# Second mixer: the low-rank gate product moves from a plain fp32 matmul to one stacked float32r matmul

A Trainium2 kernel in raw Bass, reviewed for correctness before it was run.

## The reference

~~~python
import math
import jax
import jax.numpy as jnp
from jax import lax
import numpy as np
import jax, jax.numpy as jnp
D_MODEL = 2048
BATCH = 1
SEQ = 256
DEPTH = 1
D_MIX = D_MODEL
D_POOL = D_MIX // 2
POOL_WINDOWS = (2, 4, 8, 16)
N_POOL_GROUPS = len(POOL_WINDOWS)
POOL_GROUP = D_POOL // N_POOL_GROUPS
D_ATTN = D_MIX - D_POOL
HEAD_DIM = 128
N_HEADS = D_ATTN // HEAD_DIM
IDX_HEADS = 16
IDX_DIM = 64
TOPK_MAX = 256
Q_BLOCK = 128
D_FF = 5632
CONV_WIDTH = 3
EPS = 1e-6
D_IN = D_POOL + 3 * D_ATTN + IDX_HEADS * IDX_DIM + IDX_DIM + IDX_HEADS
def rmsnorm(x, g):
    xf = x.astype(jnp.float32)
    y = xf * lax.rsqrt(jnp.mean(xf * xf, axis=-1, keepdims=True) + EPS)
    return (y * g.astype(jnp.float32)).astype(x.dtype)
def pool_mixer(u, pool_w, pool_scale):
    B, S, C = u.shape
    uf = u.astype(jnp.float32)
    csum = jnp.concatenate([jnp.zeros((B, 1, C), jnp.float32), jnp.cumsum(uf, axis=1)], axis=1)
    t = jnp.arange(S)
    outs = []
    for gi, w in enumerate(POOL_WINDOWS):
        lo = jnp.maximum(t + 1 - w, 0)
        cnt = (t + 1 - lo).astype(jnp.float32)[None, :, None]
        c_g = csum[:, :, gi * POOL_GROUP:(gi + 1) * POOL_GROUP]
        mean = (c_g[:, 1:] - c_g[:, lo]) / cnt
        outs.append(mean - uf[:, :, gi * POOL_GROUP:(gi + 1) * POOL_GROUP])
    d = jnp.stack(outs, axis=2).astype(u.dtype)
    y = jnp.einsum('bsgc,gcd->bsgd', d, pool_w).reshape(B, S, C)
    return y * pool_scale
def dsa_attention(q, k, v, q_idx, k_idx, w_idx):
    B, S, H, Dh = q.shape
    topk = min(TOPK_MAX, S // 4)
    n_blocks = S // Q_BLOCK
    key_pos = jnp.arange(S)
    scale = Dh ** -0.5
    neg = jnp.finfo(jnp.float32).min
    def one_block(blk):
        start = blk * Q_BLOCK
        qb = lax.dynamic_slice_in_dim(q, start, Q_BLOCK, axis=1)
        qib = lax.dynamic_slice_in_dim(q_idx, start, Q_BLOCK, axis=1)
        wb = lax.dynamic_slice_in_dim(w_idx, start, Q_BLOCK, axis=1)
        q_pos = start + jnp.arange(Q_BLOCK)
        rel = jax.nn.relu(jnp.einsum('bthd,bsd->bths', qib.astype(jnp.float32), k_idx.astype(jnp.float32)))
        iscore = jnp.einsum('bths,bth->bts', rel, wb.astype(jnp.float32))
        causal = key_pos[None, :] <= q_pos[:, None]
        iscore = jnp.where(causal[None], iscore, neg)
        _, sel = lax.top_k(iscore, topk)
        valid = sel <= q_pos[None, :, None]
        k_sel = jax.vmap(lambda kb, ib: kb[ib])(k, sel)
        v_sel = jax.vmap(lambda vb, ib: vb[ib])(v, sel)
        s = jnp.einsum('bthd,btjhd->bhtj', qb, k_sel).astype(jnp.float32) * scale
        s = jnp.where(valid[:, None], s, neg)
        p = jax.nn.softmax(s, axis=-1).astype(v.dtype)
        return jnp.einsum('bhtj,btjhd->bthd', p, v_sel)
    out = lax.map(one_block, jnp.arange(n_blocks, dtype=jnp.int32))
    return jnp.transpose(out, (1, 0, 2, 3, 4)).reshape(B, S, H * Dh)
def conv_ffn(h, w_up, conv_w, conv_b, w_down):
    B, S, _ = h.shape
    up = h @ w_up
    up_p = jnp.pad(up, ((0, 0), (CONV_WIDTH - 1, 0), (0, 0)))
    c = conv_b + sum(conv_w[j] * up_p[:, j:j + S] for j in range(CONV_WIDTH))
    gate, val = jnp.split(c, 2, axis=-1)
    return (jax.nn.silu(gate) * val) @ w_down
def first_inputs(seed: int = 0) -> dict:
    key = jax.random.key(seed)
    ks = jax.random.split(key, 14)
    f32 = jnp.float32
    nrm = lambda k, shape, s: jax.random.normal(k, shape, f32) * s
    return {
        "x": nrm(ks[0], (BATCH, SEQ, D_MODEL), 1.0),
        "attn_norm_g": 1.0 + nrm(ks[1], (D_MODEL,), 0.02),
        "w_in": nrm(ks[2], (D_MODEL, D_IN), D_MODEL ** -0.5),
        "pool_w": nrm(ks[3], (N_POOL_GROUPS, POOL_GROUP, POOL_GROUP), POOL_GROUP ** -0.5),
        "pool_scale": 1.0 + nrm(ks[4], (D_POOL,), 0.02),
        "q_norm_g": 1.0 + nrm(ks[5], (HEAD_DIM,), 0.02),
        "k_norm_g": 1.0 + nrm(ks[6], (HEAD_DIM,), 0.02),
        "w_out": nrm(ks[7], (D_MIX, D_MODEL), D_MIX ** -0.5),
        "ffn_norm_g": 1.0 + nrm(ks[8], (D_MODEL,), 0.02),
        "w_up": nrm(ks[9], (D_MODEL, 2 * D_FF), D_MODEL ** -0.5),
        "conv_w": nrm(ks[10], (CONV_WIDTH, 2 * D_FF), CONV_WIDTH ** -0.5),
        "conv_b": nrm(ks[11], (2 * D_FF,), 0.01),
        "w_down": nrm(ks[12], (D_FF, D_MODEL), D_FF ** -0.5),
    }
def first_block(x, attn_norm_g, w_in, pool_w, pool_scale, q_norm_g, k_norm_g, w_out,
              ffn_norm_g, w_up, conv_w, conv_b, w_down):
    B, S, _ = x.shape
    for _layer in range(DEPTH):
        h = rmsnorm(x, attn_norm_g)
        z = h @ w_in
        o = 0
        u_pool = z[..., o:o + D_POOL]; o += D_POOL
        q = z[..., o:o + D_ATTN].reshape(B, S, N_HEADS, HEAD_DIM); o += D_ATTN
        k = z[..., o:o + D_ATTN].reshape(B, S, N_HEADS, HEAD_DIM); o += D_ATTN
        v = z[..., o:o + D_ATTN].reshape(B, S, N_HEADS, HEAD_DIM); o += D_ATTN
        q_idx = z[..., o:o + IDX_HEADS * IDX_DIM].reshape(B, S, IDX_HEADS, IDX_DIM); o += IDX_HEADS * IDX_DIM
        k_idx = z[..., o:o + IDX_DIM]; o += IDX_DIM
        w_idx = z[..., o:o + IDX_HEADS] * (IDX_HEADS ** -0.5) * (IDX_DIM ** -0.5)
        q = rmsnorm(q, q_norm_g)
        k = rmsnorm(k, k_norm_g)
        y_pool = pool_mixer(u_pool, pool_w, pool_scale)
        y_attn = dsa_attention(q, k, v, q_idx, k_idx, w_idx)
        x = x + jnp.concatenate([y_pool, y_attn], axis=-1) @ w_out
        x = x + conv_ffn(rmsnorm(x, ffn_norm_g), w_up, conv_w, conv_b, w_down)
    return x
D_MIX_2 = D_MODEL
CONV_W = D_MIX_2 // 2
CONV_GROUPS = 16
GLA_HEADS = 4
GLA_DV = D_MIX_2 - CONV_W
HEAD_V = GLA_DV // GLA_HEADS
GLA_DK = GLA_DV // 2
HEAD_K = GLA_DK // GLA_HEADS
GATE_RANK = 16
GATE_TAU = 16
CHUNK = 64
CONV_K = 3
D_IN_2 = 3 * CONV_W + 2 * GLA_DK + 2 * GLA_DV + GATE_RANK
def rmsnorm_2(x, w):
    x32 = x.astype(jnp.float32)
    y = x32 * lax.rsqrt(jnp.mean(x32 * x32, axis=-1, keepdims=True) + EPS)
    return (y * w.astype(jnp.float32)).astype(x.dtype)
def causal_dwconv3(u, w):
    s = u.shape[1]
    up = jnp.pad(u, ((0, 0), (CONV_K - 1, 0), (0, 0)))
    return up[:, :s] * w[0] + up[:, 1:s + 1] * w[1] + up[:, 2:] * w[2]
def gla_chunked(q, k, v, log_a):
    bsz, s, h, dk = q.shape
    dv = v.shape[-1]
    nc = s // CHUNK
    def to_chunks(t):
        return t.reshape(bsz, nc, CHUNK, h, t.shape[-1]).transpose(1, 0, 3, 2, 4).astype(jnp.float32)
    mask = jnp.tril(jnp.ones((CHUNK, CHUNK), dtype=bool))[None, None, :, :, None]
    def step(state, inp):
        qc, kc, vc, gc = inp
        b = jnp.cumsum(gc, axis=2)
        diff = b[:, :, :, None, :] - b[:, :, None, :, :]
        decay = jnp.exp(jnp.where(mask, diff, -jnp.inf))
        scores = jnp.einsum('bhid,bhjd,bhijd->bhij', qc, kc, decay)
        o = jnp.einsum('bhij,bhje->bhie', scores, vc) + jnp.einsum('bhid,bhde->bhie', qc * jnp.exp(b), state)
        b_last = b[:, :, -1:, :]
        state = jnp.exp(b_last[:, :, 0, :])[..., None] * state + jnp.einsum(
            'bhjd,bhje->bhde', kc * jnp.exp(b_last - b), vc)
        return state, o
    state0 = jnp.zeros((bsz, h, dk, dv), jnp.float32)
    _, o = lax.scan(step, state0, (to_chunks(q), to_chunks(k), to_chunks(v), to_chunks(log_a)))
    return o.transpose(1, 0, 3, 2, 4).reshape(bsz, s, h, dv)
def hybrid_mixer(h, w_in, conv_w, gate_w2, gate_b, gla_norm_w, w_out):
    bsz, s, _ = h.shape
    proj = h @ w_in
    splits = np.cumsum([CONV_W, CONV_W, CONV_W, GLA_DK, GLA_DK, GLA_DV, GLA_DV])
    cb, cc, cx, q, k, v, r, a_lr = jnp.split(proj, splits, axis=-1)
    y_conv = cb * causal_dwconv3(cc * cx, conv_w)
    log_a = jax.nn.log_sigmoid((a_lr @ gate_w2 + gate_b).astype(jnp.float32)) / GATE_TAU
    q = q.reshape(bsz, s, GLA_HEADS, HEAD_K) * (HEAD_K ** -0.5)
    k = k.reshape(bsz, s, GLA_HEADS, HEAD_K)
    v = v.reshape(bsz, s, GLA_HEADS, HEAD_V)
    log_a = log_a.reshape(bsz, s, GLA_HEADS, HEAD_K)
    o = gla_chunked(q, k, v, log_a).astype(h.dtype)
    o = rmsnorm_2(o, gla_norm_w) * jax.nn.silu(r.reshape(bsz, s, GLA_HEADS, HEAD_V))
    y_gla = o.reshape(bsz, s, GLA_DV)
    return jnp.concatenate([y_conv, y_gla], axis=-1) @ w_out
def conv_ffn_2(h, w_up, ffn_conv_w, w_down):
    u = causal_dwconv3(h @ w_up, ffn_conv_w)
    g, val = jnp.split(u, 2, axis=-1)
    return (jax.nn.silu(g) * val) @ w_down
def second_inputs(seed: int = 0) -> dict:
    key = jax.random.key(seed)
    ks = jax.random.split(key, 20)
    n = jax.random.normal
    f = jnp.float32
    L = DEPTH
    return {
        "x": n(ks[0], (BATCH, SEQ, D_MODEL), f),
        "c": n(ks[1], (BATCH, D_MODEL), f),
        "w_mod": n(ks[2], (L, D_MODEL, 6 * D_MODEL), f) * (0.5 * D_MODEL ** -0.5),
        "b_mod": 0.01 * n(ks[3], (L, 6 * D_MODEL), f),
        "mix_pre_w": 1.0 + 0.05 * n(ks[4], (L, D_MODEL), f),
        "mix_post_w": 1.0 + 0.05 * n(ks[5], (L, D_MODEL), f),
        "w_in": n(ks[6], (L, D_MODEL, D_IN_2), f) * D_MODEL ** -0.5,
        "conv_w": n(ks[7], (L, CONV_K, CONV_W), f) * CONV_K ** -0.5,
        "gate_w2": n(ks[8], (L, GATE_RANK, GLA_DK), f) * GATE_RANK ** -0.5,
        "gate_b": 0.01 * n(ks[9], (L, GLA_DK), f),
        "gla_norm_w": 1.0 + 0.05 * n(ks[10], (L, HEAD_V), f),
        "w_out": n(ks[11], (L, D_MIX_2, D_MODEL), f) * D_MIX_2 ** -0.5,
        "ffn_pre_w": 1.0 + 0.05 * n(ks[12], (L, D_MODEL), f),
        "ffn_post_w": 1.0 + 0.05 * n(ks[13], (L, D_MODEL), f),
        "w_up": n(ks[14], (L, D_MODEL, 2 * D_FF), f) * D_MODEL ** -0.5,
        "ffn_conv_w": n(ks[15], (L, CONV_K, 2 * D_FF), f) * CONV_K ** -0.5,
        "w_down": n(ks[16], (L, D_FF, D_MODEL), f) * D_FF ** -0.5,
    }
def second_block(x, c, w_mod, b_mod, mix_pre_w, mix_post_w, w_in, conv_w, gate_w2, gate_b, gla_norm_w,
              w_out, ffn_pre_w, ffn_post_w, w_up, ffn_conv_w, w_down):
    c_act = jax.nn.silu(c)
    for l in range(DEPTH):
        mod = (c_act @ w_mod[l] + b_mod[l])[:, None, :]
        sh_m, sc_m, g_m, sh_f, sc_f, g_f = jnp.split(mod, 6, axis=-1)
        h = rmsnorm_2(x, mix_pre_w[l]) * (1 + sc_m) + sh_m
        y = hybrid_mixer(h, w_in[l], conv_w[l], gate_w2[l], gate_b[l], gla_norm_w[l], w_out[l])
        x = x + g_m * rmsnorm_2(y, mix_post_w[l])
        h = rmsnorm_2(x, ffn_pre_w[l]) * (1 + sc_f) + sh_f
        y = conv_ffn_2(h, w_up[l], ffn_conv_w[l], w_down[l])
        x = x + g_f * rmsnorm_2(y, ffn_post_w[l])
    return x
def setup_inputs(seed=0):
    out = dict(first_inputs(seed))
    for name, value in second_inputs(seed + 1).items():
        if name != "x":
            out[name + "_2"] = value
    return out
def reference(
    x, attn_norm_g, w_in, pool_w, pool_scale, q_norm_g, k_norm_g, w_out, ffn_norm_g, w_up,
    conv_w, conv_b, w_down, c_2, w_mod_2, b_mod_2, mix_pre_w_2, mix_post_w_2, w_in_2, conv_w_2,
    gate_w2_2, gate_b_2, gla_norm_w_2, w_out_2, ffn_pre_w_2, ffn_post_w_2, w_up_2, ffn_conv_w_2,
    w_down_2,
):
    x = first_block(
        x, attn_norm_g, w_in, pool_w, pool_scale, q_norm_g, k_norm_g, w_out, ffn_norm_g, w_up,
        conv_w, conv_b, w_down,
    )
    return second_block(
        x, c_2, w_mod_2, b_mod_2, mix_pre_w_2, mix_post_w_2, w_in_2, conv_w_2, gate_w2_2,
        gate_b_2, gla_norm_w_2, w_out_2, ffn_pre_w_2, ffn_post_w_2, w_up_2, ffn_conv_w_2,
        w_down_2,
    )
_drawn_inputs = setup_inputs
def setup_inputs(seed=0):
    import zlib
    import numpy as np
    out = dict(_drawn_inputs(seed))
    spreads = {}
    factors = {'pool_scale': 4.679,
     'q_norm_g': 8.0,
     'k_norm_g': 8.0,
     'ffn_norm_g': 4.056,
     'conv_b': 8.0,
     'b_mod_2': 4.57,
     'mix_pre_w_2': 13.27,
     'mix_post_w_2': 40.816,
     'gate_w2_2': 2.964,
     'gate_b_2': 200.0,
     'gla_norm_w_2': 200.0,
     'ffn_pre_w_2': 20.405,
     'ffn_post_w_2': 42.136}
    for name, (base, spread) in spreads.items():
        noise = np.random.default_rng([zlib.crc32(name.encode()), seed]).standard_normal(out[name].shape)
        drawn = base * np.exp(spread * noise) if base else spread * noise
        out[name] = jnp.asarray(drawn.astype(out[name].dtype))
    for name, factor in factors.items():
        out[name] = (out[name] * factor).astype(out[name].dtype)
    return out
~~~

## The kernel before

This version passed the check below.

Parts that the change does not touch are left out, as marked.

~~~python
from contextlib import ExitStack
import numpy as np
import concourse.bass as bass
from concourse import mybir
F32 = mybir.dt.float32
F32R = mybir.dt.float32r
ALU = mybir.AluOpType
ACT = mybir.ActivationFunctionType
AX_X = mybir.AxisListType.X
P = 128
D = 2048
S = 256
TT = S // P
KT = D // P
F = 5632
FT = F // P
EPS = 1e-6
NEG = float(np.finfo(np.float32).min)
HEADS = 8
HD = 128
IDX_HEADS = 16
IDX_DIM = 64
TOPK = S // 4
WINDOWS = (2, 4, 8, 16)
GLA_HEADS = 4
GLA_DV = 256
CHUNK = 64
NCHUNK = S // CHUNK
GATE_RANK = 16
GATE_TAU = 16
LEVELS = (128, 64, 32, 16, 8, 4, 2, 1)
BLOCK = 512
KC = 4
CHUNK_EL = KC * BLOCK
HALF = CHUNK_EL // 2
RAW_SLOTS = 4
HL_SLOTS = 4
BLOCK_CHUNKS = KT // KC
UNIT_OPS = 4
IDX_REST = IDX_DIM + IDX_HEADS
# ... lines 41 to 44 left out
C_ID, C_ONE, C_LVL, C_RST, C_TRI, C_INV = 0, 128, 256, 256 + 768, 256 + 768 + 256, 256 + 768 + 384
C_N = C_INV + 64
A_ATTN, A_FFN, A_PSC, A_MPRE, A_FPRE, A_MPOST, A_GB, A_QG, A_KG, A_GLA, A_CW = 0, 16, 32, 40, 56, 72, 88, 92, 93, 94, 96
A_ROWS = 120
B_MOD, B_FPOST, B_ROWS = 0, 96, 112
CONV_ROWS = 2 * FT
N_FIRST, N_SECOND = 2, 20
DOWN_BODY = 8
# ... lines 53 to 71 left out
WITH_UNIT = "ggggmgmgmggm"
UP_WITH_UNIT = "ggmgmg" * 2
DOWN_WITH_UNIT = "gmgmgmgmgggg"
STREAM = (
# ... lines 76 to 109 left out
ORDER, PH = plan()
RAW_OF = {m: n for n, (kind, m) in enumerate(ORDER) if kind == "g"}
RAW_OF_MOD = {k: n for n, (kind, k) in enumerate(ORDER) if kind == "m"}
# ... lines 113 to 119 left out
def two_blocks(nc, consts, x_in, out, w):
    with ExitStack() as ctx:
        def sb(name, shape, dt=F32):
            return ctx.enter_context(nc.sbuf_tensor(name, shape, dt))
        sems = {}
        def sem(name):
            if name not in sems:
                sems[name] = ctx.enter_context(nc.semaphore(name))
# ... lines 128 to 139 left out
        REGION = 23200
        with nc.sbuf_tensor("region", [P, REGION], F32) as region:
            pass
        region_r = sb("region_r", [P, REGION], F32R)
        ps = ctx.enter_context(nc.psum_tensor("ps", [P, 4096], F32))
        def reg(at, n):
            return region[:, at:at + n]
        def main(g):
            return ps[:, 1024 * g:1024 * (g + 1)]
        SIDE = 2048
        def side(b, n=512):
            return ps[:, SIDE + 512 * b:SIDE + 512 * b + n]
        def quad(g):
            return ps[:, 2048 * g:2048 * (g + 1)]
        def turn_bank(p, k):
            if p in (1, 3):
# ... lines 156 to 169 left out
        SS, MS, SD, RSTD = 0, 8, 16, 24
        MOD_SUM, SCALE_M, SCALE_F = 32, 48, 64
        QK_SS, QK_SD = 80, 112
        MX, NMX, RSUM, RINV = 144, 152, 160, 168
        E_LAST = 176
        O_SS, O_SD = 192, 200
        P_SS, P_SD, P_RSTD = 264, 272, 276
        GP = 216
        WIDX = 232
        SPARE = 284
        N_SS, E_SS, LAST = 288, 320, 328
        EPS_AT = 287
# ... lines 182 to 185 left out
        def zw(b):
            return region[:, 1024 * b:1024 * b + 2048].rearrange("p (f s) -> p f s", f=8)
        pool_w = reg(12288, 2048).rearrange("p (g c d) -> p g c d", g=4, c=2)
        kT = reg(14336, 2048).rearrange("p (h s) -> p h s", h=HEADS)
        qT = reg(16384, 2048).rearrange("p (h s) -> p h s", h=HEADS)
        widxT = region[0:IDX_HEADS, 22176:22176 + S]
        kidxT = reg(22432, 256)
        rest1 = reg(18432, KT * IDX_REST)
        relu_buf = reg(18432, 1024).rearrange("p (b j s) -> p b j s", b=2, j=2)
        sc_buf = reg(18432, 2048).rearrange("p (b n) -> p b n", b=2)
        iscore = reg(20512, 512).rearrange("p (t s) -> p t s", t=TT)
        work = reg(21024, 512).rearrange("p (t s) -> p t s", t=TT)
        top8 = reg(21536, 128).rearrange("p (n e) -> p n e", e=8)
        notsel = reg(21664, 512).rearrange("p (t s) -> p t s", t=TT)
        win = [reg(22176 + 512 * n, 512).rearrange("p (f s) -> p f s", f=2) for n in range(2)]
        pT = [reg(512 * u, 512) if u < 4 else reg(20512 + 512 * (u - 4), 512) for u in range(6)]
        dT = zw(2)
        yT_attn = zw(4)
        yT_pool = zw(6)
        A1, A2, A3, A4, A5, A6 = (12288 + 1024 * n for n in range(6))
        def head_tok(at):
            return reg(at, 1024).rearrange("p (h s) -> p h s", h=GLA_HEADS)
        q_last = reg(18432, 1536).rearrange("p (n s) -> p n s", n=8)
        cross = reg(19968, 512).rearrange("p (h s) -> p h s", h=GLA_HEADS)
        rest2 = reg(20992, KT * GATE_RANK)
        a_lrT = region[0:GATE_RANK, 20224:20224 + S]
        gate_w2 = region[0:GATE_RANK, 20480:20480 + 512]
        o_gla = reg(A2, 2048).rearrange("p (t h e) -> p t h e", t=TT, h=GLA_HEADS)
        yT_gla = zw(0)
        cc, cx, cb = zw(6), zw(8), zw(10)
        yT_conv = cb
        q_lvl_at = (A2, A2 + 512) * (len(LEVELS) // 2)
        g = reg(0, FT * S).rearrange("p (f s) -> p f s", f=FT)
        c_gate = reg(11264, 1024).rearrange("p (f s) -> p f s", f=4)
        c_val = reg(12288, 1024).rearrange("p (f s) -> p f s", f=4)
        up_low = [reg(13312 + 1024 * b, 1024).rearrange("p (f s) -> p f s", f=4) for b in range(2)]
        up_sum = [reg(15360 + 1024 * b, 1024).rearrange("p (f s) -> p f s", f=4) for b in range(2)]
        y = reg(12288, 4096).rearrange("p (t d) -> p t d", t=TT)
        g_row = reg(18432, 2048)
        a_raw = region_r[:, 10240:18432].rearrange("p (k l s) -> p k l s", k=KT, l=2)
        xt_up = reg(18432, 4096).rearrange("p (k s) -> p k s", k=KT)
        a_raw_up = region_r[:, 2048:10240].rearrange("p (k l s) -> p k l s", k=KT, l=2)
        rstd_row = (reg(20512, S), reg(22528, S))
        rstd_diag = [reg(at, S).rearrange("p (t s) -> p t s", t=TT) for at in (20768, 22784)]
        a_first = region_r[:, 20992:22016].rearrange("p (k l s) -> p k l s", k=2, l=2)
        rows = nc.dram_tensor("gate_rows", (2, D), F32).ap()
        def attention_unit(u):
            return (0, 4 * u, 4, P) if u < 2 else (1, 2 * (u - 2), 2, S)
        N_UNITS = 6
        def pool_bank(e):
            return side(3) if e % 2 == 0 else main(0)[:, BLOCK * (e // 2):BLOCK * (e // 2 + 1)]
        ATTEND = ((0, 0, 0, 4), (1, 0, 1, 5), (0, 1, 0, 5), (1, 1, 2, 6))
# ... lines 238 to 245 left out
        RUNS = {
# ... lines 247 to 253 left out
        K_ORDER = {name: (0, 1, 2, 3) for name in RUNS}
        K_ORDER["out2"] = (2, 3, 0, 1)
        FILL = {"in1": 0, "out1": 2, "up1": 3, "in2": 5, "out2": 6, "up2": 7}
        SCALED = ((0, 1, 2), (3, 4, 5), (6, 7))
# ... lines 258 to 261 left out
        HALVED_LOW = {"in1": 10240, "in2": 22016}
# ... lines 263 to 275 left out
        REST = {"in1": rest1, "in2": rest2}
        BEFORE_DOWN = {"down1": PH["up1"].pairs[-1], "down2": PH["up2"].pairs[-1]}
# ... lines 278 to 281 left out
        def _(sp):
# ... lines 283 to 385 left out
            sp.wait_ge(sem("pv_done"), 4)
            sp.dma_start(gate_w2, w["gate_w2_2"]).then_inc(sem("gate_loaded"), 16)
            load_rest("in2", w["w_in_2"], IN2_REST, GATE_RANK)
            down("down1", w["w_down"])
# ... lines 390 to 400 left out
        def _(act):
# ... lines 402 to 666 left out
            def rectify(n):
                K = P * (n // 8 + 1)
# ... lines 669 to 679 left out
            def soft_exp(u):
                t, h0, nh, K = attention_unit(u)
                s = sc_buf[:, u % 2, 0:nh * K]
                act.wait_ge(sem("sm_ready"), u + 1)
                nc.scalar.activation(s, s, ACT.Exp, scale=HD ** -0.5).then_inc(sem("p_exp"), 1)
            def probs_out(u):
                act.wait_ge(sem("p_turned"), u + 1)
# ... lines 687 to 788 left out
            up("up1", 0, scale_up)
            down("down1", 0, "up1")
            load_table(2)
            for t in range(TT):
                for n in range(4):
                    act.wait_ge(sem("x2_new"), 4 * t + n + 1)
                    square_of_x(2, t, n, slice(BLOCK * n, BLOCK * (n + 1)))
                deviation(2, t)
                lead("in2", range(t, t + 1))
            act.wait_ge(sem("scales_ready"), 1)
            norm(2, "in2", sm(SCALE_M, KT), modc[:, 0:KT])
            xg, ta = head_tok(A1), head_tok(A2)
            r_gate = reg(4096, 2048)
            def row_out(q):
                act.wait_ge(sem("gains_ready"), q + 1)
                with nc.allow_non_contiguous_dma(reason="a vector from columns to a row"):
                    act.dma_start(rows[q].rearrange("(k p) -> p k", p=P), sm(GP, KT)).then_inc(sem("row_out"), 16)
            def row_in(q):
                act.wait_ge(sem("row_out"), 16 * (q + 1))
                act.dma_start(g_row, rows[q].rearrange("(o d) -> o d", o=1).partition_broadcast(P)).then_inc(sem("row_ready"), 16)
            def mixer2(at):
                if at == 10:
                    act.wait_ge(w_used, 2 * (PH["in2"].rest + 1))
                    nc.scalar.activation(a_lrT, side(0)[0:GATE_RANK, 0:S], ACT.Copy).then_inc(sem("alrT_ready"), 1)
                if at == 14:
                    act.wait_ge(sem("gate_mm"), 1)
                    for h in range(GLA_HEADS):
                        nc.scalar.activation(xg[:, h, :], ps[:, SIDE + S * h:SIDE + S * (h + 1)], ACT.Identity,
                                             bias=colA(A_GB + h)).then_inc(sem("xg_ready"), 1)
                if at == 17:
                    nc.scalar.activation(sm(E_LAST), ones[:, 0:1], ACT.Exp)
                if at == 15:
                    act.wait_ge(sem("xg_ready"), 4)
                    link(nc.scalar.activation(ta, xg, ACT.Abs))
                    link(nc.scalar.activation(ta, ta, ACT.Exp, scale=-1.0))
                    nc.scalar.activation(ta, ta, ACT.Ln, bias=ones[:, 0:1]).then_inc(sem("ln_ready"), 1)
                if at >= 18 and at % 2 == 0 and (at - 18) // 2 < len(LEVELS):
                    act.wait_ge(sem("lvl_diff"), (at - 18) // 2 + 1)
                    link(nc.scalar.activation(reg(A1, 1024), reg(A1, 1024), ACT.Abs))
                    nc.scalar.activation(reg(A1, 1024), reg(A1, 1024), ACT.Exp, scale=-1.0).then_inc(sem("lvl_exp"), 1)
                if at == 37:
                    act.wait_ge(epi_done, blocks_before("in2") + 6)
                    nc.scalar.activation(r_gate, r_gate, ACT.Silu).then_inc(sem("r_silu"), 1)
                if at in (39, 43):
                    b = (at - 39) // 4
# ... lines 834 to 836 left out
                if at == 39:
                    act.wait_ge(sem("o_done"), 1)
                    nc.scalar.activation(o_gla.rearrange("p t h e -> p (t h e)"), ps[:, SIDE:SIDE + 2048], ACT.Copy).then_inc(sem("o_out"), 1)
                    act.wait_ge(sem("o_out"), 1)
                    nc.scalar.activation(reg(A4, 2048), o_gla.rearrange("p t h e -> p (t h e)"), ACT.Square).then_inc(sem("o_sq"), 1)
# ... lines 842 to 848 left out
                if at == 46:
                    act.wait_ge(sem("o_turned"), 1)
                    for f in range(8):
                        nc.scalar.activation(yT_gla[:, f, :], ps[:, SIDE + S * f:SIDE + S * (f + 1)], ACT.Copy,
                                             scale=colA(A_GLA + f % 2)).then_inc(sem("yT_gla_ready"), 1)
            pairs("in2", epi_z, GATE_RANK, mixer2)
            act.wait_ge(sem("yT_gla_ready"), 8)
            nc.scalar.activation(a_first[:, :, 0, :], yT_gla[:, 0:2, :], ACT.Copy).then_inc(act_hi, 1)
# ... lines 857 to 891 left out
            for t in range(TT):
                for n in range(4):
# ... lines 894 to 897 left out
                    at = D * t + BLOCK * n
                    square(ps[:, at:at + BLOCK], at, E_SS + 4 * t + n if n < 3 else LAST + 10 + t).then_inc(sem(f"end_sq{t}"), 1)
                post_deviation(2 + t)
        @block.vector
        def _(dve):
# ... lines 903 to 908 left out
            def low_half(m, half, r=0):
                n, hh = RAW_OF[m], 2 * m + half
                dve.wait_ge(hi_ready, hh + 1 + r * 16)
                v.tensor_tensor(w_lo[:, hh % HL_SLOTS, :], raw[:, n % RAW_SLOTS, half * HALF:(half + 1) * HALF],
                                w_hi[:, hh % HL_SLOTS, :].bitcast(F32), ALU.subtract).then_inc(lo_ready, 1)
            def rest_lows(name, cols):
                n_el = KT * cols // 2
                for half in range(2):
                    hh = 2 * PH[name].rest + half
                    dve.wait_ge(hi_ready, hh + 1)
                    v.tensor_tensor(w_lo[:, hh % HL_SLOTS, 0:n_el], REST[name][:, half * n_el:(half + 1) * n_el],
                                    w_hi[:, hh % HL_SLOTS, 0:n_el].bitcast(F32), ALU.subtract).then_inc(lo_ready, 1)
            def lead(name, halves=range(4)):
                for h in halves:
# ... lines 923 to 981 left out
            HALVES = (slice(0, D // 2), slice(D // 2, D))
            def normed_block(p, c):
                normed(p, 1, slice(BLOCK * c, BLOCK * (c + 1)))
            def norm(p, name, scale, shift=None):
                f = FILL[name]
                def lows(k):
                    if shift is not None and k == 0:
                        dve.wait_ge(sem("shifted_hi"), p - 1)
                        v.tensor_tensor(a_lo[:, 0, :], xt[:, 0, :], a_hi[:, 0, :].bitcast(F32), ALU.subtract).then_inc(sem("shifted_lo"), 1)
                        dve.wait_ge(act_hi, 8 * f + 1)
                        v.tensor_tensor(a_lo[:, 1, :], xt[:, 1, :], a_hi[:, 1, :].bitcast(F32), ALU.subtract).then_inc(act_ready, 1)
                        return
                    dve.wait_ge(act_hi, 8 * f + k + 1)
# ... lines 995 to 1033 left out
            def split_mixed(name, src, kts, done):
                for n, k in enumerate(kts):
                    at = 2 * (k % 4)
                    dve.wait_ge(act_hi, 8 * FILL[name] + done + n + 1)
                    v.tensor_tensor(a_lo[:, 2 * k:2 * k + 2, :], src[:, at:at + 2, :], a_hi[:, 2 * k:2 * k + 2, :].bitcast(F32),
                                    ALU.subtract).then_inc(act_ready, 1)
            def epi_none(ph, blk, i0, i, r):
                pass
# ... lines 1042 to 1106 left out
            def down(name, q, up_name):
                ph, up_ph = PH[name], PH[up_name]
                def split_g(j, kt, r):
                    dve.wait_ge(sem("g_hi"), FT * q + j + 1 + DOWN_BODY * r)
                    v.tensor_tensor(a_lo[:, j % 4, :], g[:, bass.ds(kt, 1), :].rearrange("p f s -> p (f s)"),
                                    a_hi[:, j % 4, :].bitcast(F32), ALU.subtract).then_inc(sem("g_split"), 1)
                for j in range(4):
                    split_g(j, j, 0)
# ... lines 1115 to 1140 left out
            def fill_first(name, gain):
# ... lines 1142 to 1146 left out
                for h in range(2):
# ... lines 1148 to 1151 left out
                    v.tensor_tensor(a_raw[:, 2 * h, 1, :], xt[:, 2 * h, :], a_raw[:, 2 * h, 0, :].bitcast(F32),
                                    ALU.subtract).then_inc(sem("first_ready"), 1)
                    dve.wait_ge(hi_ready, h + 1)
                    v.tensor_tensor(w_lo[:, h, BLOCK:HALF], raw[:, 0, at + BLOCK:at + HALF], w_hi[:, h, BLOCK:HALF].bitcast(F32),
                                    ALU.subtract).then_inc(lo_ready, 1)
                    dve.wait_ge(act_hi, h + 1)
                    v.tensor_tensor(a_raw[:, 2 * h + 1, 1, :], xt[:, 2 * h + 1, :], a_raw[:, 2 * h + 1, 0, :].bitcast(F32),
                                    ALU.subtract).then_inc(act_ready, 1)
                for k in range(2, KT // 2):
                    if k == 2:
                        lead(name, (k,))
                    dve.wait_ge(act_hi, k + 1)
                    v.tensor_tensor(a_raw[:, 2 * k:2 * k + 2, 1, :], xt[:, 2 * k:2 * k + 2, :], a_raw[:, 2 * k:2 * k + 2, 0, :].bitcast(F32),
                                    ALU.subtract).then_inc(act_ready, 1)
                    if k > 2:
                        lead(name, (k,))
# ... lines 1168 to 1178 left out
            def scaled_lo(n, src, k):
                dve.wait_ge(act_hi, 8 * (FILL[("in1", "up1")[n]] + 1) + k + 1)
                v.tensor_tensor(a_lo[:, 2 * k:2 * k + 2, :], src[:, 2 * k:2 * k + 2, :], a_hi[:, 2 * k:2 * k + 2, :].bitcast(F32),
                                ALU.subtract).then_inc(act_ready, 1)
            def fill_up(k):
                dve.wait_ge(act_hi, 8 * FILL["up1"] + k + 1)
                v.tensor_tensor(a_raw_up[:, 2 * k:2 * k + 2, 1, :], xt_up[:, 2 * k:2 * k + 2, :],
                                a_raw_up[:, 2 * k:2 * k + 2, 0, :].bitcast(F32), ALU.subtract).then_inc(act_ready, 1)
            def rest1_out():
                dve.wait_ge(w_used, 2 * (PH["in1"].rest + 1))
# ... lines 1189 to 1198 left out
            def index_sum(n):
                t, b = divmod(n, 8)
                K = P * (t + 1)
# ... lines 1202 to 1216 left out
            def reach(t):
                K = P * (t + 1)
# ... lines 1219 to 1221 left out
            def best(t, rounds):
                K = P * (t + 1)
# ... lines 1224 to 1226 left out
            def left(t):
                K = P * (t + 1)
                link(v.tensor_tensor(notsel[:, t, 0:K], iscore[:, t, 0:K], work[:, t, 0:K], ALU.is_equal))
            def soft_shift(u):
# ... lines 1231 to 1237 left out
                link(v.tensor_reduce(sm(MX, nh), s, AX_X, ALU.max))
                v.tensor_tensor(s, s, sm(MX, nh).unsqueeze(2).to_broadcast([P, nh, K]), ALU.subtract).then_inc(sem("sm_ready"), 1)
            def soft_norm(u):
                t, h0, nh, K = attention_unit(u)
# ... lines 1242 to 1246 left out
            def mixer1(at):
# ... lines 1248 to 1260 left out
                if at in (21, 27):
# ... lines 1262 to 1265 left out
                    zz = reg(2048 + 2048 * n, 2048).rearrange("p (n d) -> p n d", d=HD)
                    v.tensor_tensor(zz, zz, sm(QK_SS + 16 * n, 16).unsqueeze(2).to_broadcast([P, 16, HD]), ALU.mult).then_inc(sem("qk_normed"), 1)
                if 14 <= at < 22:
                    index_sum(2 * (at - 14))
# ... lines 1270 to 1279 left out
                if at in (19, 26):
# ... lines 1281 to 1284 left out
                    link(v.tensor_reduce(ss, src, AX_X, ALU.add))
                    v.tensor_scalar(ss, ss, 1.0 / HD, EPS, ALU.mult, ALU.add).then_inc(sem("qk_ms"), 1)
                if at in (25, 27, 28):
                    first = {25: 1, 27: 3, 28: 5}[at]
# ... lines 1289 to 1337 left out
            def add_down(t, n):
# ... lines 1339 to 1342 left out
                cols, at = slice(BLOCK * n, BLOCK * (n + 1)), D * t + BLOCK * n
                v.tensor_tensor(x[:, t, cols], ps[:, at:at + BLOCK], x[:, t, cols], ALU.add).then_inc(sem("x2_new"), 1)
            for n in range(4):
                add_down(0, n)
# ... lines 1347 to 1360 left out
            GS = HD ** -0.5
# ... lines 1362 to 1369 left out
            def level_diff(n):
# ... lines 1371 to 1375 left out
                else:
                    v.tensor_copy(xg[:, :, P:S], bb[:, :, P:S])
                    v.tensor_tensor(xg[:, :, 0:P], bb[:, :, 0:P], bb[:, :, P - 1:P].to_broadcast([P, GLA_HEADS, P]),
                                    ALU.subtract).then_inc(sem("lvl_diff"), 1)
                    return
                v.tensor_tensor(reg(A1, 1024).rearrange("p (c s) -> p c s", s=2 * s), b4,
                                b4[:, :, s - 1:s].to_broadcast([P, 512 // s, 2 * s]), ALU.subtract).then_inc(sem("lvl_diff"), 1)
            def second_half(a, half):
                if half == 1:
# ... lines 1385 to 1400 left out
            def level_sum(n):
# ... lines 1402 to 1415 left out
                if half > 1:
# ... lines 1417 to 1419 left out
                    return
                both = ps[:, SIDE:SIDE + 2048].rearrange("p (b n) -> p b n", b=4)[:, :, 0:384].rearrange("p b (m s) -> p b m s", m=2)
                tmp = reg(A6, 1024).rearrange("p (b m s) -> p b m s", b=4, m=2)
                link(v.tensor_tensor(tmp, both[:, :, :, 64:192], ident.unsqueeze(1).unsqueeze(1).to_broadcast([P, 4, 2, P]), ALU.mult))
# ... lines 1424 to 1441 left out
                    oo = reg(A2, 2048).rearrange("p (t n) -> p t n", t=TT)[:, :, 512 * b:512 * (b + 1)]
                    v.tensor_tensor(oo, oo, z[:, 4 + b, :].rearrange("p (t n) -> p t n", t=TT), ALU.mult).then_inc(sem("o_gated"), 1)
            def mix_taps(b, j, shift):
                if j == 1:
                    dve.wait_ge(sem("mix_tap"), 12 * b + 4)
                else:
                    dve.wait_ge(sem("mix_tap"), 12 * b + 8)
                for f in range(4 * b, 4 * b + 4):
                    v.scalar_tensor_tensor(out=cx[:, f, shift:], in0=cc[:, f, 0:S - shift], scalar=colA(A_CW + 8 * j + f),
                                           in1=cx[:, f, shift:], op0=ALU.mult, op1=ALU.add).then_inc(sem("mix_tap"), 1)
            def conv_out(b):
                dve.wait_ge(sem("mix_tap"), 12 * b + 12)
                dve.wait_ge(epi_done, blocks_before("in2") + 11 + b)
                v.tensor_tensor(cb[:, 4 * b:4 * b + 4, :], cb[:, 4 * b:4 * b + 4, :], cx[:, 4 * b:4 * b + 4, :],
                                ALU.mult).then_inc(sem("yT_conv_ready"), 1)
            def gains(wcols, first):
                dve.wait_ge(sem("modc_ready"), first // 4 + 4)
                if first > 32:
                    dve.wait_ge(sem("row_out"), 16)
                v.tensor_tensor(sm(GP, KT), modc[:, first:first + KT], wcols, ALU.mult).then_inc(sem("gains_ready"), 1)
            def mixer2(at):
                if at == 16:
                    log_decay()
                if at == 17:
                    decay_sums()
                if at >= 18 and at % 2 == 0 and (at - 18) // 2 < len(LEVELS):
                    level_diff((at - 18) // 2)
                if at >= 19 and at % 2 == 1 and (at - 19) // 2 < len(LEVELS):
                    level_q((at - 19) // 2)
                if at >= 22 and at % 2 == 0 and (at - 22) // 2 < len(LEVELS) - 1:
                    level_sum((at - 22) // 2)
                if at == 37:
                    level_sum(len(LEVELS) - 1)
                if at in (40, 41):
                    mix_taps(0, 41 - at, at - 39)
                if at == 40:
                    gains(colA(A_MPOST, KT), 32)
                if at == 41:
                    o_means()
                if at in (44, 45):
                    mix_taps(1, 45 - at, at - 43)
                if at == 43:
                    o_norm()
                if at == 44:
                    o_gate()
                if at == 47:
                    conv_out(0)
            pairs("in2", epi_none, GATE_RANK, mixer2)
            dve.wait_ge(act_hi, 8 * FILL["out2"] + 1)
            v.tensor_tensor(a_first[:, :, 1, :], yT_gla[:, 0:2, :], a_first[:, :, 0, :].bitcast(F32), ALU.subtract).then_inc(act_ready, 1)
            lead("out2", range(3))
            sum_halved("in2", 5, 1, 1)
# ... lines 1494 to 1546 left out
            for t in range(TT):
                for n in range(4):
                    dve.wait_ge(sem(f"end_sq{t}"), n + 1)
                    cols, at = slice(BLOCK * n, BLOCK * (n + 1)), D * t + BLOCK * n
                    if n == 2:
                        post_mean(E_SS, t, 2 + t)
                    v.tensor_tensor(y[:, t, cols], ps[:, at:at + BLOCK], g_row[:, cols], ALU.mult).then_inc(sem("y_gated"), 1)
                post_rstd(2 + t)
                dve.wait_ge(sem("y_gated"), 1 + 4 * (t + 1))
# ... lines 1556 to 1558 left out
        def _(pool):
            gp = nc.gpsimd
            seq = [0]
            def link(ins):
                seq[0] += 1
                ins.then_inc(sem("pool_step"), 1)
                pool.wait_ge(sem("pool_step"), seq[0])
            gp.memset(reg(0, S), 1.0).then_inc(sem("blank"), 1)
            pool.wait_ge(sem("qkT_ready"), 4)
            for n, win_size in enumerate(WINDOWS):
                pool.wait_ge(epi_done, 7 + n // 2)
                u = yT_pool[:, 2 * n:2 * n + 2, :]
                cur, sh, b = u, 1, 0
                while sh < win_size:
                    nxt = win[b]
                    link(gp.tensor_tensor(nxt[:, :, sh:], cur[:, :, sh:], cur[:, :, 0:S - sh], ALU.add))
                    link(gp.tensor_copy(nxt[:, :, 0:sh], cur[:, :, 0:sh]))
                    cur, b, sh = nxt, 1 - b, 2 * sh
                mean = win[b]
                link(gp.tensor_scalar(mean[:, :, 16:], cur[:, :, 16:], 1.0 / win_size, None, ALU.mult))
                link(gp.tensor_tensor(mean[:, :, 0:16], cur[:, :, 0:16],
                                      con[:, C_INV + 16 * n:C_INV + 16 * n + 16].unsqueeze(1).to_broadcast([P, 2, 16]), ALU.mult))
                gp.tensor_tensor(dT[:, 2 * n:2 * n + 2, :], mean, u, ALU.subtract).then_inc(sem("d_ready"), 1)
                pool.wait_ge(sem("d_ready"), n + 1)
            pool.wait_ge(epi_done, blocks_before("in2") + 1)
            gp.memset(reg(A5, 1024), 0.0).then_inc(sem("sc_zero"), 1)
            for n in range(len(LEVELS) - 1):
                pool.wait_ge(sem("lvl_exp"), n + 1)
                if n:
                    pool.wait_ge(sem("lvl_mm"), n)
                gp.tensor_tensor(reg(A3, 1024), reg(1024, 1024), reg(A1, 1024), ALU.mult).then_inc(sem("k_lvl"), 1)
            for b in range(2):
                pool.wait_ge(epi_done, blocks_before("in2") + 9 + b)
                gp.tensor_tensor(cc[:, 4 * b:4 * b + 4, :], cc[:, 4 * b:4 * b + 4, :], cx[:, 4 * b:4 * b + 4, :],
                                 ALU.mult).then_inc(sem("ccx_ready"), 1)
        @block.tensor
        def _(pe):
            mmul = nc.tensor.matmul
            def three(dst, lhs_hi, lhs_lo, rhs_hi, rhs_lo, start, stop):
                mmul(dst, lhs_hi, rhs_hi, start=start, stop=False, skip_group_check=True)
                mmul(dst, lhs_hi, rhs_lo, start=False, stop=False, skip_group_check=True)
                return mmul(dst, lhs_lo, rhs_hi, start=False, stop=stop, skip_group_check=True)
            def rest(name, cols):
                a = a_raw if name == "in1" else a_hl
                if name == "in1":
                    pe.wait_ge(sem("cols_ready"), 4)
# ... lines 1605 to 1639 left out
            def half_M(dst, hh, kts, first, last, r, a=a_hl, bank_free=None, pair_done=None):
                def columns(kk, ft):
                    return slice(kk * BLOCK + ft * P, kk * BLOCK + (ft + 1) * P)
                def rounded():
                    for kk, kt in enumerate(kts):
                        if pair_done and kk:
                            pe.wait_ge(act_ready, pair_done)
                        for ft in range(4):
                            if bank_free and kk == 0 and ft == 3:
                                pe.wait_ge(epi_done, bank_free)
                            mm = mmul(dst[:, BLOCK * ft:BLOCK * (ft + 1)], w_hi[:, hh % HL_SLOTS, columns(kk, ft)],
                                      a[:, kt, :, :].rearrange("p l s -> p (l s)"), start=first and kk == 0,
                                      stop=last and kk == len(kts) - 1, skip_group_check=True)
                    return mm
                def remaining():
                    pe.wait_ge(lo_ready, hh + 1 + 16 * r)
                    for kk, kt in enumerate(kts):
                        for ft in range(4):
                            mm = mmul(dst[:, BLOCK * ft + S:BLOCK * (ft + 1)], w_lo[:, hh % HL_SLOTS, columns(kk, ft)], a[:, kt, 0, :],
                                      start=False, stop=False, skip_group_check=True)
                    return mm
                if hh % 2 == 0:
# ... lines 1662 to 1665 left out
            def half_S(dst, hh, kts, first, last):
                def columns(kk, ft):
                    return slice(kk * S + ft * P, kk * S + (ft + 1) * P)
                def rounded():
                    for kk, kt in enumerate(kts):
                        for ft in range(2):
                            mm = mmul(dst[:, BLOCK * ft:BLOCK * (ft + 1)], w_hi[:, hh % HL_SLOTS, columns(kk, ft)],
                                      a_hl[:, kt, :, :].rearrange("p l s -> p (l s)"), start=first and kk == 0,
                                      stop=last and kk == len(kts) - 1, skip_group_check=True)
# ... lines 1675 to 1703 left out
            LATE = (((2,), (4,), (), (5, 6, 7)), ((), (6, 7), (), ())) + (((), (4, 5), (6,), (7,)),) * 2
# ... lines 1705 to 1772 left out
            def down(name, q):
# ... lines 1774 to 1785 left out
                def both(j, r):
                    pe.wait_ge(sem("g_split"), FT * q + j + 1 + DOWN_BODY * r)
                    for half in range(2):
                        half_down(j, half, r).then_inc(w_used, 1)
                pe.wait_ge(sem("up_summed"), 22 * (q + 1) - 1)
                for j in range(2):
                    pe.wait_ge(sem("g_split"), FT * q + j + 1)
                    for half in range(2):
                        half_down(j, half, 0, (0,))
# ... lines 1795 to 1806 left out
                for t in range(TT):
                    tok = slice(t * P, (t + 1) * P)
                    for n in range(4):
                        bank = ps[:, t * D + n * BLOCK:t * D + (n + 1) * BLOCK]
                        wc = slice(n % 2 * BLOCK, (n % 2 + 1) * BLOCK)
                        for j in last:
                            slot = (2 * (ph.m0 + j) + n // 2) % HL_SLOTS
                            end = j == FT - 1
                            if t == 0 and n == 0:
                                pe.wait_ge(sem("g_split"), FT * q + j + 1)
                            if t == 0 and n % 2 == 0:
                                pe.wait_ge(lo_ready, 2 * (ph.m0 + j) + n // 2 + 1)
# ... lines 1819 to 1889 left out
            def index_scores(n):
                t, b = divmod(n, 8)
                K = P * (t + 1)
# ... lines 1893 to 1941 left out
            def pool_mix(e):
# ... lines 1943 to 1948 left out
                for f in range(2):
                    for c in range(2):
                        mm = mmul(pool_bank(e)[:, S * f:S * (f + 1)], pool_w[:, e, c, P * f:P * (f + 1)], dT[:, 2 * e + c, :],
                                  start=(c == 0), stop=(c == 1), skip_group_check=True)
                mm.then_inc(sem("pool_mixed"), 1)
            def mixer1(at):
# ... lines 1955 to 2002 left out
            def level_scores(n):
# ... lines 2004 to 2008 left out
                    pe.wait_ge(sem("k_lvl"), n + 1)
                    if n >= 2:
                        pe.wait_ge(sem("lvl_sum"), n - 1)
                for h in range(GLA_HEADS):
                    if n == 0:
                        mm = mmul(side(0)[:, P * h:P * (h + 1)], head_tok(A3)[:, h, 0:P], reg(q_lvl_at[0] + P * h, P), start=True,
                                  stop=True, skip_group_check=True)
                        continue
                    for t in range(TT):
                        tok = slice(t * P, (t + 1) * P)
                        if last:
                            mm = mmul(side(h)[:, 192 * t:192 * (t + 1)], head_tok(1024)[:, h, tok], q_last[:, TT * h + t, :], start=True,
                                      stop=True, skip_group_check=True)
                        else:
                            at = 64 * (TT * h + t)
                            mm = mmul(side(2 * (n % 2))[:, at:at + 64], head_tok(A3)[:, h, tok], reg(q_lvl_at[n] + at, 64), start=True,
                                      stop=True, skip_group_check=True)
                mm.then_inc(sem("lvl_mm"), 1)
            def mixer2(at):
                if at == 11:
                    pe.wait_ge(sem("alrT_ready"), 1)
                    pe.wait_ge(sem("gate_loaded"), 16)
                    for h in range(GLA_HEADS):
                        mm = mmul(ps[:, SIDE + S * h:SIDE + S * (h + 1)], gate_w2[:, h * HD:(h + 1) * HD], a_lrT, start=True, stop=True,
                                  skip_group_check=True)
                    mm.then_inc(sem("gate_mm"), 1)
                if at >= 19 and at % 2 == 1 and (at - 19) // 2 < len(LEVELS) - 1:
                    level_scores((at - 19) // 2)
                if at == 34:
                    level_scores(len(LEVELS) - 1)
                if at == 37:
                    pe.wait_ge(sem("lvl_sum"), len(LEVELS))
                    sc = reg(A5, 1024).rearrange("p (h t i) -> p h t i", h=GLA_HEADS, t=TT)
                    for t in range(TT):
                        for h in range(GLA_HEADS):
                            dst = side(2 * t, 1024)[:, GLA_DV * h:GLA_DV * (h + 1)]
                            mm = mmul(dst, sc[:, h, t, :], vv(t, h), start=True, stop=t == 0, skip_group_check=True)
                            if t == 1:
                                mm = mmul(dst, cross[:, h, :], vv(0, h), start=False, stop=True, skip_group_check=True)
                    mm.then_inc(sem("o_done"), 1)
                if at == 44:
                    pe.wait_ge(sem("o_gated"), 2)
                    for f in range(8):
                        for t in range(TT):
                            mm = nc.tensor.transpose(ps[:, SIDE + S * f + P * t:SIDE + S * f + P * (t + 1)],
                                                     reg(A2, 2048).rearrange("p (t n) -> p t n", t=TT)[:, t, f * P:(f + 1) * P], ident)
                    mm.then_inc(sem("o_turned"), 1)
            pairs("in2", GATE_RANK, mixer2, norm=2)
            pairs("out2")
            pe.wait_ge(epi_done, blocks_before("up2") - 1)
# ... lines 2059 to 2064 left out
VECTORS = ["attn_norm_g", "w_in", "pool_w", "pool_scale", "q_norm_g", "k_norm_g", "w_out", "ffn_norm_g", "w_up", "conv_w", "conv_b",
           "w_down", "c_2", "w_mod_2", "b_mod_2", "mix_pre_w_2", "mix_post_w_2", "w_in_2", "conv_w_2", "gate_w2_2", "gate_b_2",
           "gla_norm_w_2", "w_out_2", "ffn_pre_w_2", "ffn_post_w_2", "w_up_2", "ffn_conv_w_2", "w_down_2"]
def kernel(**inputs):
# ... lines 2069 to 2072 left out
    def dram(name, a):
        arrays[name] = a
        return nc.dram_tensor(name, a.shape, F32, kind="ExternalInput").ap()
# ... lines 2076 to 2086 left out
    out = nc.dram_tensor("out_x", (S, D), F32, kind="ExternalOutput").ap()
# ... lines 2088 to 2091 left out
~~~

## The change

The gate product `a_lr @ gate_w2` contracts over only 16 rows, yet it ran as a full fp32 matmul. The change splits both operands into a rounded high part and a remainder, and stacks three 16-row groups at partitions 0, 32 and 64. One 80-row float32r matmul per head then gives hi·hi + lo·hi + hi·lo, as the other projections of the kernel do. Pool zeroes the gaps between the groups ahead of time. ScalarE writes the high parts and VectorE the remainders, a few chunks before the product is needed.

~~~diff
--- before.py
+++ after.py
@@ -207,10 +207,12 @@
             return reg(at, 1024).rearrange("p (h s) -> p h s", h=GLA_HEADS)
         q_last = reg(18432, 1536).rearrange("p (n s) -> p n s", n=8)
         cross = reg(19968, 512).rearrange("p (h s) -> p h s", h=GLA_HEADS)
         rest2 = reg(20992, KT * GATE_RANK)
-        a_lrT = region[0:GATE_RANK, 20224:20224 + S]
         gate_w2 = region[0:GATE_RANK, 20480:20480 + 512]
+        GATE_ROWS = 64 + GATE_RANK
+        w_stack = region_r[0:GATE_ROWS, 18432:18432 + 512]
+        a_stack = region_r[0:GATE_ROWS, 18944:18944 + S]
         o_gla = reg(A2, 2048).rearrange("p (t h e) -> p t h e", t=TT, h=GLA_HEADS)
         yT_gla = zw(0)
         cc, cx, cb = zw(6), zw(8), zw(10)
         yT_conv = cb
@@ -806,11 +808,17 @@
             def row_in(q):
                 act.wait_ge(sem("row_out"), 16 * (q + 1))
                 act.dma_start(g_row, rows[q].rearrange("(o d) -> o d", o=1).partition_broadcast(P)).then_inc(sem("row_ready"), 16)
             def mixer2(at):
+                if at == 8:
+                    act.wait_ge(sem("gate_loaded"), 16)
+                    act.wait_ge(sem("stack_zero"), 1)
+                    for row in (0, 64):
+                        nc.scalar.activation(w_stack[row:row + GATE_RANK, :], gate_w2, ACT.Copy).then_inc(sem("gate_hi"), 1)
                 if at == 10:
                     act.wait_ge(w_used, 2 * (PH["in2"].rest + 1))
-                    nc.scalar.activation(a_lrT, side(0)[0:GATE_RANK, 0:S], ACT.Copy).then_inc(sem("alrT_ready"), 1)
+                    for row in (0, 32):
+                        nc.scalar.activation(a_stack[row:row + GATE_RANK, :], side(0)[0:GATE_RANK, 0:S], ACT.Copy).then_inc(sem("alrT_hi"), 1)
                 if at == 14:
                     act.wait_ge(sem("gate_mm"), 1)
                     for h in range(GLA_HEADS):
                         nc.scalar.activation(xg[:, h, :], ps[:, SIDE + S * h:SIDE + S * (h + 1)], ACT.Identity,
@@ -1459,8 +1467,16 @@
                 if first > 32:
                     dve.wait_ge(sem("row_out"), 16)
                 v.tensor_tensor(sm(GP, KT), modc[:, first:first + KT], wcols, ALU.mult).then_inc(sem("gains_ready"), 1)
             def mixer2(at):
+                if at == 9:
+                    dve.wait_ge(sem("gate_hi"), 2)
+                    v.tensor_tensor(w_stack[32:32 + GATE_RANK, :], gate_w2, w_stack[0:GATE_RANK, :].bitcast(F32),
+                                    ALU.subtract).then_inc(sem("gate_lo"), 1)
+                if at == 10:
+                    dve.wait_ge(sem("alrT_hi"), 2)
+                    v.tensor_tensor(a_stack[64:64 + GATE_RANK, :], side(0)[0:GATE_RANK, 0:S], a_stack[0:GATE_RANK, :].bitcast(F32),
+                                    ALU.subtract).then_inc(sem("alrT_ready"), 1)
                 if at == 16:
                     log_decay()
                 if at == 17:
                     decay_sums()
@@ -1579,8 +1595,10 @@
                 link(gp.tensor_tensor(mean[:, :, 0:16], cur[:, :, 0:16],
                                       con[:, C_INV + 16 * n:C_INV + 16 * n + 16].unsqueeze(1).to_broadcast([P, 2, 16]), ALU.mult))
                 gp.tensor_tensor(dT[:, 2 * n:2 * n + 2, :], mean, u, ALU.subtract).then_inc(sem("d_ready"), 1)
                 pool.wait_ge(sem("d_ready"), n + 1)
+            pool.wait_ge(sem("g_split"), 8)
+            gp.memset(region[0:GATE_ROWS, 18432:18432 + 512 + S], 0.0).then_inc(sem("stack_zero"), 1)
             pool.wait_ge(epi_done, blocks_before("in2") + 1)
             gp.memset(reg(A5, 1024), 0.0).then_inc(sem("sc_zero"), 1)
             for n in range(len(LEVELS) - 1):
                 pool.wait_ge(sem("lvl_exp"), n + 1)
@@ -2026,11 +2044,11 @@
                 mm.then_inc(sem("lvl_mm"), 1)
             def mixer2(at):
                 if at == 11:
                     pe.wait_ge(sem("alrT_ready"), 1)
-                    pe.wait_ge(sem("gate_loaded"), 16)
+                    pe.wait_ge(sem("gate_lo"), 1)
                     for h in range(GLA_HEADS):
-                        mm = mmul(ps[:, SIDE + S * h:SIDE + S * (h + 1)], gate_w2[:, h * HD:(h + 1) * HD], a_lrT, start=True, stop=True,
+                        mm = mmul(ps[:, SIDE + S * h:SIDE + S * (h + 1)], w_stack[:, h * HD:(h + 1) * HD], a_stack, start=True, stop=True,
                                   skip_group_check=True)
                     mm.then_inc(sem("gate_mm"), 1)
                 if at >= 19 and at % 2 == 1 and (at - 19) // 2 < len(LEVELS) - 1:
                     level_scores((at - 19) // 2)
~~~

## The check

The check is the build for the chip, then a run in the instruction-level simulator with its race detector on. The run must end, and the outputs must be finite and agree with the reference within bounds. The ways it can end:

A. it passes
B. a data race: two accesses to the same memory (SBUF, PSUM or DRAM) that nothing orders, a PSUM bank conflict among them
C. a semaphore race: a wait that different increments can meet, or an increment or clear that is not ordered with a wait and can change what the wait sees
D. deadlock or hang: instructions wait on each other for ever, whether the build finds the cycle, the simulator stops, or the run times out
E. NaN or inf turns up in an output or on the way
F. wrong values: finite, but they differ from the reference by more than the check allows
G. a read of memory that was never written or still holds another tile's data, or an access out of bounds
H. the build refuses the kernel: no space, an operand or instruction that the hardware rules do not allow, or a check of the builder such as low-precision accumulation
I. the chip stops the program with an error

## The review, before the run

**Algebra of the stack.** `w_stack` holds hi at rows 0 and 64 and lo at row 32. `a_stack` holds hi at rows 0 and 32 and lo at row 64. Row by row the product is w_hi·a_hi, w_lo·a_hi and w_hi·a_lo. Only lo·lo is dropped, as in `three`. Rows 16–31 and 48–63 must add nothing to the product; here they are to be zero in both operands. The memset covers `region[0:GATE_ROWS, 18432:18432 + 512 + S]`, columns 18432–19199 of 80 partitions, which is exactly both stacks. No NaN and no unwritten read follows.

**Order on the stacks.**
- Pool's memset increments `stack_zero`. ScalarE waits for it at 8, before any stack write; its writes at 10 follow in program order.
- VectorE writes row 32 after `gate_hi` 2 and row 64 after `alrT_hi` 2. ScalarE increments each exactly twice.
- PE waits for `alrT_ready` 1 and `gate_lo` 1. Through VectorE these cover all ScalarE writes and the memset.
- The dropped PE wait on `gate_loaded` now stands on ScalarE, ahead of every use of `gate_w2`.

**Reuse of columns 18432–19199.**
- Earlier users are `rest1`, `relu_buf`/`sc_buf` and `xt_up` (18432–22527). Pool waits for `g_split` 8, the eighth VectorE split in down1. By then up1's fill is over on ScalarE and VectorE, since `g_hi` precedes `g_split`. VectorE alone increments `g_split`, so no other increment can meet the wait.
- Later users are `q_last` (18432–19967) and `g_row`. The last level of queries falls at 33, after `log_decay` at 16, whose input descends from `gate_mm`. `g_row` is loaded only after the gains at 40.
- `gate_w2` (20480), `rest2` (20992) and the A buffers (ending at 18432) do not overlap the stacks.
- The definitions of `xt` and of the normalised-x buffer are left out. `xt` serves `fill_first` beside `a_raw` (10240–18431) and `rest1` (18432–19711), so it should lie below 10240. The normalised-x buffer for in2 is written after `g_split` 8 and before 8. If it reached 18432 it would race with the memset. This place deserves the least trust; nothing shown puts it there.

**PSUM.** `side(0)` is read twice by ScalarE, then by VectorE after `alrT_hi` 2, so the two reads cannot collide. PE overwrites the bank only after `alrT_ready`. Each gate matmul is its own group in disjoint columns, so clearing the bank's written bits harms nothing.

**Deadlock.** VectorE now blocks at 9 on ScalarE's 8, which needs only the early load and the memset. VectorE's 10 waits for ScalarE's 10, which waits for `w_used` of in2's rest. That needs VectorE's `rest_lows` and the chunk lows before it to precede its own 10. The ScalarE wait already worked, so the rest's high halves precede 10 there, and VectorE walks the same chunk order. `rest1_out` already makes VectorE wait for the rest of in1 in the same way. The loop body of `pairs` is not shown, so a small risk stays.

**Operand rules.** All start partitions are 0, 32 or 64, with 16 partitions each. Both SBUF inputs of the first subtraction start in quadrant 0, so the VectorE rule on inputs in different quadrants (the Trainium skill, "VectorE: DVE Perf Modes") is not touched. The second subtraction has one PSUM input and one SBUF input. Outputs in another quadrant than the inputs are allowed.

The matmul has K=80, M=128, N=256, all from partition 0, with both operands float32r. The memset goes through the fp32 alias of the region, but its zeros are exact in float32r. Every nonzero row is written through the float32r tensor, as elsewhere in the kernel.

**Numerics.** The remainder is taken against the stored high part through `.bitcast(F32)`. The three-term error is of the kind the large projections already carry.

Four more semaphores are added, and the visible names stay under the 256 on the core, of which some are reserved.

Chances: A 0.74, B 0.08, C 0.01, D 0.05, E 0.01, F 0.04, G 0.01, H 0.05, I 0.01.
Forecast: A

## The result

The version read memory that it had not written, or went out of bounds.

~~~text
RuntimeError: Attempt to read data for sbuf tensor region_r (id: 17) accessed memory that's potentially conflicting with
  - region (line 141, 
~~~

## The repair

A later version passed the same check. Against the failing version:

~~~diff
--- before.py
+++ after.py
@@ -803,18 +803,21 @@
             r_gate = reg(4096, 2048)
             def row_out(q):
                 act.wait_ge(sem("gains_ready"), q + 1)
                 with nc.allow_non_contiguous_dma(reason="a vector from columns to a row"):
                     act.dma_start(rows[q].rearrange("(k p) -> p k", p=P), sm(GP, KT)).then_inc(sem("row_out"), 16)
             def row_in(q):
                 act.wait_ge(sem("row_out"), 16 * (q + 1))
                 act.dma_start(g_row, rows[q].rearrange("(o d) -> o d", o=1).partition_broadcast(P)).then_inc(sem("row_ready"), 16)
             def mixer2(at):
+                if at == 7:
+                    nc.scalar.activation(region_r[0:GATE_ROWS, 18432:18432 + 512 + S], con[0:GATE_ROWS, 0:512 + S], ACT.Copy,
+                                         scale=0.0).then_inc(sem("stack_zero"), 1)
                 if at == 8:
                     act.wait_ge(sem("gate_loaded"), 16)
                     act.wait_ge(sem("stack_zero"), 1)
                     for row in (0, 64):
                         nc.scalar.activation(w_stack[row:row + GATE_RANK, :], gate_w2, ACT.Copy).then_inc(sem("gate_hi"), 1)
                 if at == 10:
                     act.wait_ge(w_used, 2 * (PH["in2"].rest + 1))
                     for row in (0, 32):
                         nc.scalar.activation(a_stack[row:row + GATE_RANK, :], side(0)[0:GATE_RANK, 0:S], ACT.Copy).then_inc(sem("alrT_hi"), 1)
@@ -1590,20 +1593,18 @@
                     link(gp.tensor_tensor(nxt[:, :, sh:], cur[:, :, sh:], cur[:, :, 0:S - sh], ALU.add))
                     link(gp.tensor_copy(nxt[:, :, 0:sh], cur[:, :, 0:sh]))
                     cur, b, sh = nxt, 1 - b, 2 * sh
                 mean = win[b]
                 link(gp.tensor_scalar(mean[:, :, 16:], cur[:, :, 16:], 1.0 / win_size, None, ALU.mult))
                 link(gp.tensor_tensor(mean[:, :, 0:16], cur[:, :, 0:16],
                                       con[:, C_INV + 16 * n:C_INV + 16 * n + 16].unsqueeze(1).to_broadcast([P, 2, 16]), ALU.mult))
                 gp.tensor_tensor(dT[:, 2 * n:2 * n + 2, :], mean, u, ALU.subtract).then_inc(sem("d_ready"), 1)
                 pool.wait_ge(sem("d_ready"), n + 1)
-            pool.wait_ge(sem("g_split"), 8)
-            gp.memset(region[0:GATE_ROWS, 18432:18432 + 512 + S], 0.0).then_inc(sem("stack_zero"), 1)
             pool.wait_ge(epi_done, blocks_before("in2") + 1)
             gp.memset(reg(A5, 1024), 0.0).then_inc(sem("sc_zero"), 1)
             for n in range(len(LEVELS) - 1):
                 pool.wait_ge(sem("lvl_exp"), n + 1)
                 if n:
                     pool.wait_ge(sem("lvl_mm"), n)
                 gp.tensor_tensor(reg(A3, 1024), reg(1024, 1024), reg(A1, 1024), ALU.mult).then_inc(sem("k_lvl"), 1)
             for b in range(2):
                 pool.wait_ge(epi_done, blocks_before("in2") + 9 + b)
~~~

## Which parts matter

Each of these was run through the same check:

- only the part of the repair at lines 812 to 812 (from `if at == 8:`) of the failing version: failed with a data race ("RaceCondition: Single-core race (core 0) / WRITE(region_r) without proper synchronization with prior op WRITE(region) which is Pool instruction #39, but this WRITE is only synchronized with Pool instructions through #38. / Prior Instruction I-6846 :  PL Memset wait:S[g_split]>=8 out=[dt.float32@region_set+18432:[[23200, 80], [1, 768]]] mode=Const constant=0  update:S[stack_zero]++1")
- only the part of the repair at lines 1599 to 1600 (from `pool.wait_ge(sem("g_split"), 8)`) of the failing version: deadlocked ("DeadlockException: Deadlock detected! / simulate(): machine quiescent with 55 timeline(s) still parked — deadlock: /   core 0 I-11694: parked on DeviceAcquire { device: Engine { engine: PE, component: WAIT_STAGE }, role: OTHER, parts: DeviceParts { mask: 65535, mode: 0 } }")

## Why

**The fault.** Two tensors share the same bytes. Line 141 opens `with nc.sbuf_tensor("region", [P, REGION], F32) as region:` and closes it at once with `pass`. The next line, `region_r = sb("region_r", [P, REGION], F32R)`, then takes the place just freed. The checker tracks which of the two names wrote a byte last, and can refuse a read through one name of bytes that still belong to the other.

The change writes the zeros through the first name:

`gp.memset(region[0:GATE_ROWS, 18432:18432 + 512 + S], 0.0)`

This hands 80 partitions by 768 columns to `region`. ScalarE and VectorE then write both stacks through `region_r`, but only in rows 0–15, 32–47 and 64–79. Rows 16–31 and 48–63, which are 32 partitions over all 768 columns, stay with `region`.

At 9 and 10 VectorE reads rows 0–15 of each stack, which ScalarE has rewritten through `region_r`. At 11 the matmul reads `w_stack[:, h * HD:(h + 1) * HD]` and `a_stack` over all 80 rows, gaps included. In the changed code this is the only read through `region_r` that touches gap rows. It fits the message: a read for `region_r` conflicts with `region (line 141, `.

The version before kept to the rule here. `a_lrT` and `gate_w2` were both written and read through `region`.

**The repair.** It has two parts.
- At 7, ScalarE writes `region_r[0:GATE_ROWS, 18432:18432 + 512 + S]` with a `Copy` of `con` at `scale=0.0`, and increments `stack_zero`. The gap rows now belong to the name that the matmul reads.
- The Pool memset and its `pool.wait_ge(sem("g_split"), 8)` are removed.

The runs show that neither part stands alone.
- With only the first, the memset stays. ScalarE's zero write at 7 waits for nothing from it, and the tool reports `WRITE(region_r) without proper synchronization with prior op WRITE(region)`. That run stopped at the race, so it does not show whether the read would also have been refused.
- With only the second, nothing increments `stack_zero`. In code order ScalarE's waiter, `act.wait_ge(sem("stack_zero"), 1)` at 8, comes before its `gate_hi` and `alrT_hi` increments. Their holder of progress, the memset's increment, no longer exists. ScalarE waits for ever, and VectorE and PE stop behind it, at 9 and at 11 at the latest. The message names a PE instruction parked but not its wait.

The gap rows hold zeros before and after the repair. What changes is the name they are written under, the engine that writes them and the point at which it does so. The repair therefore meets the ownership rule rather than correcting a value. The `wait_ge` on `stack_zero` stays useful, as it orders the zero write before ScalarE's own stack writes. The row layout, the lo parts and the PE waits were not touched.

**Not settled.** The message is cut off and names no instruction, so the matmul is found by elimination among the lines shown. Keeping Pool and writing the memset through `region_r`, with the `g_split` wait kept, is not run.

## On a chip

Nothing shown suggests harm on a chip: by the code the two names cover the same bytes, the memset is ordered before the matmul through `stack_zero`, and a zero has the same bits in either dtype. Only the checker is shown to object. This rests on the code and the tool messages; no chip run is shown.

## The review in hindsight

The review came up to the faulty line and passed it: "The memset goes through the fp32 alias of the region, but its zeros are exact in float32r. Every nonzero row is written through the float32r tensor, as elsewhere in the kernel." It checked the value under the alias and took it that a read through the other alias would be accepted. Earlier it had concluded "No NaN and no unwritten read follows" from the fact that the memset covers both stacks exactly. The bytes were indeed written, but that does not say under which name. G got 0.01.

Two things in the code would have shown the fault. Line 141 closes `region` before `region_r` is allocated, so the second is a new owner of an earlier tensor's bytes, and the simulator can refuse a read of bytes that still belong to an earlier one. The visible code also keeps to one name per use. Bytes written through `region_r` are read back as `a_raw[:, 2 * h, 0, :].bitcast(F32)` or `a_first[:, :, 0, :].bitcast(F32)`, and in the lines shown never through `region`. The memset is the one visible write through `region` whose bytes are then read through `region_r`. Asking, for each of the 80 rows, which name wrote it last leaves rows 16–31 and 48–63 with `region`.

The race it feared most, between the memset and an unseen buffer, was not what the run reported.

## What to carry to other kernels

When two tensors are laid over the same bytes, follow for every read which name wrote each row last; right values and right order are not enough for a checker that tracks the owner. Padding is a likely place for a mismatch: data rows are rewritten through the new name, while a blanket memset leaves the gaps with the old one. When a repair moves a write to another engine, move its semaphore increment with it and drop the old write, since the runs above race with both writes and deadlock with neither. Check too that the new engine is ordered after every earlier use of those bytes, since the old write's waits do not move with it.
